# A change to a kernel

A Trainium2 kernel in Tile. Each change is traced through the code before it is run; then its result is given, and at the end why.

## The inputs

From the reference program:

~~~python
D_MODEL = 1024
BATCH = 1
SEQ = 1024
DEPTH = 1
CHUNK = 64
N_MEM = 256
NORM_EPS = 1e-6
RW_HEAD = 64
RW_HEADS = D_MODEL // RW_HEAD
RW_WIDTH = RW_HEADS * RW_HEAD
RW_DECAY_RANK = 64
RW_ICLR_RANK = 64
RW_GATE_RANK = 160
RW_LN_EPS = 64e-5
RW_COLS = 3 * RW_WIDTH + RW_DECAY_RANK + RW_ICLR_RANK + RW_GATE_RANK
RW_SPLITS = (RW_WIDTH, 2 * RW_WIDTH, 3 * RW_WIDTH,
             3 * RW_WIDTH + RW_DECAY_RANK,
             3 * RW_WIDTH + RW_DECAY_RANK + RW_ICLR_RANK)
HG_KEY = 128
HG_HEADS = D_MODEL // HG_KEY
HG_VAL = D_MODEL // HG_HEADS
HG_WIDTH = HG_HEADS * HG_KEY
HG_VWIDTH = HG_HEADS * HG_VAL
HG_COLS = 2 * HG_WIDTH + 2 * HG_VWIDTH
HG_SPLITS = (HG_WIDTH, 2 * HG_WIDTH, 2 * HG_WIDTH + HG_VWIDTH)
GATE_COLS = 2 * D_MODEL
IN_COLS = RW_COLS + HG_COLS + GATE_COLS
XA_HEADS = 4
XA_HEAD = D_MODEL // XA_HEADS
D_FF = ((8 * D_MODEL + 3 * 256 - 1) // (3 * 256)) * 256
kernel_name = 'rwkv7_hgrn2_griffin_merge_block'
_drawn_inputs = setup_inputs
def setup_inputs(seed: int = 0) -> dict:
    key = jax.random.key(seed)
    ks = iter(jax.random.split(key, 32))
    L, D = DEPTH, D_MODEL
    def nrm(shape, scale):
        return scale * jax.random.normal(next(ks), shape, jnp.float32)
    def gain(shape):
        return 1.0 + nrm(shape, 0.02)
    return {
        'x': nrm((BATCH, SEQ, D), 1.0),
        'mem': nrm((BATCH, N_MEM, D), 1.0),
        'norm_mix_g': gain((L, D)),
        'w_in': nrm((L, D, IN_COLS), D ** -0.5),
        'rw_mu': jax.random.uniform(next(ks), (L, RW_COLS), jnp.float32),
        'rw_w0': -1.0 + nrm((L, RW_WIDTH), 0.5),
        'rw_w2': nrm((L, RW_DECAY_RANK, RW_WIDTH), 0.5 * RW_DECAY_RANK ** -0.5),
        'rw_a0': nrm((L, RW_WIDTH), 0.1),
        'rw_a2': nrm((L, RW_ICLR_RANK, RW_WIDTH), 0.5 * RW_ICLR_RANK ** -0.5),
        'rw_g2': nrm((L, RW_GATE_RANK, RW_WIDTH), RW_GATE_RANK ** -0.5),
        'rw_k_k': 0.85 + nrm((L, RW_WIDTH), 0.02),
        'rw_k_a': gain((L, RW_WIDTH)),
        'rw_r_k': nrm((L, RW_HEADS, RW_HEAD), 0.1),
        'rw_ln_w': gain((L, RW_WIDTH)),
        'rw_ln_b': nrm((L, RW_WIDTH), 0.02),
        'hg_lb_logits': nrm((L + 1, HG_WIDTH), 0.5),
        'hg_norm_g': gain((L, HG_VAL)),
        'w_out': nrm((L, D, D), D ** -0.5),
        'norm_xa_g': gain((L, D)),
        'norm_mem_g': gain((L, D)),
        'xa_wq': nrm((L, D, D), D ** -0.5),
        'xa_wk': nrm((L, D, D), D ** -0.5),
        'xa_wv': nrm((L, D, D), D ** -0.5),
        'xa_wo': nrm((L, D, D), D ** -0.5),
        'norm_ffn_g': gain((L, D)),
        'ffn_w1': nrm((L, D, D_FF), D ** -0.5),
        'ffn_w3': nrm((L, D, D_FF), D ** -0.5),
        'ffn_w2': nrm((L, D_FF, D), D_FF ** -0.5),
        'norm_final_g': gain((D,)),
    }
def setup_inputs(seed=0):
    import zlib
    import numpy as np
    out = dict(_drawn_inputs(seed))
    spreads = {}
    factors = {'norm_mix_g': 3.561,
     'rw_w2': 2.93,
     'rw_a0': 3.72,
     'rw_k_k': 64.0,
     'rw_k_a': 8.0,
     'rw_ln_w': 64.0,
     'rw_ln_b': 64.0,
     'hg_lb_logits': 2.853,
     'hg_norm_g': 21.666,
     'norm_xa_g': 8.0,
     'norm_mem_g': 8.0,
     'norm_ffn_g': 22.387,
     'norm_final_g': 7.475}
    for name, (base, spread) in spreads.items():
        noise = np.random.default_rng([zlib.crc32(name.encode()), seed]).standard_normal(out[name].shape)
        drawn = base * np.exp(spread * noise) if base else spread * noise
        out[name] = __import__('jax').numpy.asarray(drawn.astype(out[name].dtype))
    for name, factor in factors.items():
        out[name] = (out[name] * factor).astype(out[name].dtype)
    return out
~~~

## The kernel

This version passes the check below. Parts that the changes do not touch are left out, as marked.

~~~python
import math
from contextlib import ExitStack
import concourse.bass as bass
import concourse.tile as tile
from concourse import mybir
from concourse.masks import make_identity
from concourse._compat import with_exitstack
F32 = mybir.dt.float32
F32R = mybir.dt.float32r
AF = mybir.ActivationFunctionType
ALU = mybir.AluOpType
AX = mybir.AxisListType
PSUM = bass.MemoryType.PSUM
DRAM = bass.MemoryType.DRAM
P = 128
D = 1024
S = 1024
KT = D // P
HALF = 512
# ... lines 20 to 25 left out
HGC = 4096
class Pace:
    QUEUES = (("tensor", "PE"), ("scalar", "ACT"), ("vector", "DVE"), ("gpsimd", "POOL"), ("sync", "SP"))
    def __init__(self):
        self.free = {name: 0.0 for _, name in self.QUEUES}
        self.done, self.read, self.used, self.place = {}, {}, {}, {}
        self.held = set()
# ... lines 33 to 39 left out
            def tile(self, shape, dtype, **kw):
                t = pool.tile(shape, dtype, **kw)
                b = kw.get("bufs", bufs)
                ring = pace.rings.setdefault((name, kw.get("tag", kw["name"])), (b, []))[1]
                if len(ring) >= b:
                    pace.place[t.name] = pace.used.get(ring[-b], 0.0)
                ring.append(t.name)
                return t
# ... lines 48 to 53 left out
    def scratch(self, pool, shape, tag, bufs):
        return pool.tile(shape, F32, tag=tag, name=tag, bufs=bufs)
# ... lines 56 to 58 left out
    def drop(self, *ts):
        for t in ts:
            self.held.remove(t.name)
# ... lines 62 to 66 left out
    def switches(self, func):
        return func is not None and func != self.table
# ... lines 69 to 85 left out
    def note(self, e, op, a, kw):
# ... lines 87 to 89 left out
        start = max([self.free[e], self.place.get(aps[0].name, 0.0)] + [self.done.get(x.name, 0.0) for x in aps[1:]])
        late = 0.1
        if op == "dma_start":
# ... lines 93 to 97 left out
            self.landings.append(self.dma + 1.1)
            late = self.landings[-1] - start - took
        elif e == "PE":
            took, late = self.matmul(aps, op), 0.25
        elif e == "ACT":
# ... lines 103 to 107 left out
        elif e == "DVE":
# ... lines 109 to 112 left out
        elif e == "POOL":
            if kw.get("op") == ALU.pow:
                took = self.port(e, start, 0.47 + 0.156 * n, False)
            elif op == "memset":
# ... lines 117 to 120 left out
        self.free[e] = end = start + took
# ... lines 122 to 127 left out
    def port(self, e, start, took, keeps):
# ... lines 129 to 132 left out
        if keeps:
            self.shared[e].append((start, start + took))
        return took
    def matmul(self, aps, op):
        left, right = (aps[2], aps[1]) if op == "transpose" else (aps[1], aps[2])
        cols = math.prod(right.shape[1:])
        rows, outs = (next(t for t in (32, 64, 128) if t >= n) for n in (right.shape[0], math.prod(left.shape[1:])))
# ... lines 140 to 148 left out
def tile_trunk(ctx, tc, x, mem, norm_mix_g, w_in, rw_mu, rw_w0, rw_w2, rw_a0, rw_a2, rw_g2,
               rw_k_k, rw_k_a, rw_r_k, rw_ln_w, rw_ln_b, hg_lb_logits, hg_norm_g, w_out,
               norm_xa_g, norm_mem_g, xa_wq, xa_wk, xa_wv, xa_wo,
# ... lines 152 to 169 left out
    def load_vectors(pool):
# ... lines 171 to 175 left out
        at = 0
        for name, src, n in (("mu", rw_mu[0], RWC), ("w0", rw_w0[0], D), ("a0", rw_a0[0], D), ("kk", rw_k_k[0], D),
                             ("ka", rw_k_a[0], D), ("rk", rw_r_k[0].rearrange("h k -> (h k)"), D),
                             ("lb0", hg_lb_logits[0], D), ("lb1", hg_lb_logits[1], D), ("xa", norm_xa_g[0], D),
                             ("ffn", norm_ffn_g[0], D), ("mem", norm_mem_g[0], D)):
            VI[name] = at
            r = n // P
            nc.sync.dma_start(out=rows[at:at + r, :], in_=src[0:r * P].rearrange("(r c) -> r c", c=P))
            at += r
            if n % P:
                for a in range(3):
                    nc.sync.dma_start(out=rows[at:at + 1, 32 * a:32 * a + 32], in_=src[r * P:n].unsqueeze(0))
                at += 1
    def vectors(rows, psp):
# ... lines 190 to 197 left out
        nc.vector.tensor_tensor(lbm[:, 1, :], lg0, lbm[:, 0, :], op=ALU.subtract)
        nc.vector.tensor_tensor(lbm[:, 2, :], lg1, lbm[:, 0, :], op=ALU.subtract)
# ... lines 200 to 224 left out
    def split(hi, lo, src, hi_eng="act", lo_eng="pool"):
        if hi_eng == "act":
            nc.scalar.activation(hi, src, AF.Copy)
        else:
            nc.vector.tensor_copy(hi, src)
        e = nc.gpsimd if lo_eng == "pool" else nc.vector
        e.tensor_tensor(lo, src, hi.bitcast(F32), op=ALU.subtract)
    def load_split(pool, src, k0, n, hi, lo, step, bufs, alt=False, **eng):
        s3 = src.rearrange("(k p) c -> p k c", p=P)
        kt = s3.shape[1]
        for k in range(0, kt, step):
            raw = pool.tile([P, step, n], F32, tag="wraw", name="wraw", bufs=bufs)
            nc.sync.dma_start(out=raw, in_=s3[:, k:k + step, :])
            if alt:
                eng = dict(lo_eng=("pool", "dve")[k // step % 2])
            split(hi[:, k0 + k:k0 + k + step, :], lo[:, k0 + k:k0 + k + step, :], raw, **eng)
    def mm3(ps, ah, al, bh, bl, first, last):
        nc.tensor.matmul(ps, ah, bh, start=first, stop=False)
        nc.tensor.matmul(ps, ah, bl, start=False, stop=False)
        nc.tensor.matmul(ps, al, bh, start=False, stop=last)
    def normalize(src, pool, junk=None):
        n = len(src)
        ss = pool.tile([P, 3, 8], F32, tag="ss", name="ss", bufs=2)
        if junk is None:
            junk = pool.tile([P, D], mybir.dt.bfloat16, tag="junk", name="junk", bufs=1)
        for i in range(n):
            nc.scalar.activation(junk, src[i], AF.Square, accum_out=ss[:, 0, i:i + 1])
        rstd(ss[:, 2, 0:n], ss[:, 0, 0:n], ss[:, 1, 0:n], n, 1.0 / D, EPS)
        for i in range(n):
            nc.vector.tensor_scalar(src[i], src[i], ss[:, 2, i:i + 1], None, op0=ALU.mult)
    def transpose_split(src, g, hi, lo, tsl, psp, tag="tr", k0=0, kn=KT):
        n = len(src)
        for k in range(k0, k0 + kn):
            pt = psp.tile([P, HALF], F32, tag=tag, name="pt")
            for i in range(n):
                nc.tensor.transpose(pt[:, i * P:(i + 1) * P], src[i][:, k * P:(k + 1) * P], ident)
            h, l, pt = hi[:, k - k0, tsl], lo[:, k - k0, tsl], pt[:, 0:n * P]
            if g is None:
                nc.scalar.activation(h, pt, AF.Copy)
                nc.vector.tensor_tensor(l, pt, h.bitcast(F32), op=ALU.subtract)
            else:
                nc.scalar.activation(h, pt, AF.Copy, scale=vc(g, k))
                nc.vector.scalar_tensor_tensor(l, pt, vc(g, k), h.bitcast(F32), op0=ALU.mult, op1=ALU.subtract)
    def load_tokens(pool, src, t0, n):
        ts4 = []
        for i in range(t0, t0 + n):
            t = pool.tile([P, D], F32, tag="h", name="tok")
            nc.sync.dma_start(out=t, in_=src[i * P:(i + 1) * P, :])
            ts4.append(t)
        return ts4
    def scratch(name, shape):
        return dram.tile(shape, F32, name=name)
    yd = scratch("y_d", [KT, NHALF, P, HALF])
    ard = scratch("ar_d", [8, NHALF, P, 8, P])
    bkd = scratch("bk_d", [8, NHALF, P, 8, P])
    vd_ = scratch("v_d", [S, D])
    zd = scratch("z_d", [2, S // P, P, HALF])
    gd = scratch("g_d", [KT, NHALF, P, HALF])
    yad = scratch("ya_d", [S, D])
    sad = scratch("sa_d", [KT, NHALF, P, HALF])
    sbd = scratch("sb_d", [KT, NHALF, P, HALF])
    NM = mem.shape[1]
    NMT = NM // P
    md = scratch("m_d", [2, 2, P, 4 * NM])
    kd = scratch("k_d", [2, P, KT, NM])
    tok3 = lambda ap, h, c0, n: ap[h * HALF:(h + 1) * HALF, c0:c0 + n].rearrange("(i p) f -> p i f", p=P)
    mix = ctx.enter_context(ExitStack())
    upool = mix.enter_context(tpool(name="upool", bufs=1))
    uh = upool.tile([P, KT, S], F32R, name="uh")
    ul = upool.tile([P, KT, S], F32R, name="ul")
    eLall = upool.tile([P, 8, NHALF, 8], F32, name="eLall")
    wpool = mix.enter_context(tpool(name="w_in", bufs=2))
    def load_w(col, n=P):
        hi = wpool.tile([P, KT, P], F32R, tag="whi", name="whi")
        lo = wpool.tile([P, KT, P], F32R, tag="wlo", name="wlo")
        load_split(wpool, w_in[0, :, col:col + n], 0, n, hi[:, :, 0:n], lo[:, :, 0:n], 4, 2, alt=True)
        return hi, lo
    U8 = mybir.dt.uint8
    C = 128
    rst = const.tile([P, HALF], mybir.dt.bfloat16, name="rst128")
    gnc = const.tile([P, 1], F32, name="gnc")
    mk = {h: const.tile([P, P], U8, name=f"mk{h}") for h in (0, 4)}
    def hgrn_constants(pool):
        nc.gpsimd.memset(rst, 1.0)
        nc.gpsimd.memset(rst.rearrange("p (c t) -> p c t", t=C)[:, :, 0:1], 0.0)
        nc.sync.dma_start(out=gnc, in_=hg_norm_g[0].unsqueeze(1))
        same = {}
        for m in (1, 8, 4):
            d = same[m] = pool.tile([P, P], F32, name=f"same{m}")
            nc.gpsimd.memset(d, 1.0)
# ... lines 315 to 325 left out
        nc.vector.tensor_tensor(diff, same[8], same[4], op=ALU.subtract)
        nc.vector.tensor_tensor(mk[4], diff, same[1], op=ALU.mult)
        nc.vector.tensor_tensor(diff, same[4], same[8], op=ALU.subtract)
        nc.vector.tensor_scalar(diff, diff, 1.0, None, op0=ALU.add)
        nc.vector.tensor_tensor(mk[0], diff, same[1], op=ALU.mult)
    def project_fm(pool, w, h, n=P, tag="proj"):
        ps = pool.tile([P, HALF], F32, tag=tag, name="pproj")
        sl = slice(h * HALF, (h + 1) * HALF)
        for k in range(KT):
            mm3(ps[0:n, :], w[0][:, k, 0:n], w[1][:, k, 0:n], uh[:, k, sl], ul[:, k, sl], k == 0, k == KT - 1)
        return ps
    def project_tm(ps, w, i):
        ts_ = slice(i * P, (i + 1) * P)
        for k in range(KT):
            mm3(ps, uh[:, k, ts_], ul[:, k, ts_], w[0][:, k, :], w[1][:, k, :], k == 0, k == KT - 1)
    def rw_prep(rctx):
        cp = rctx.enter_context(tpool(name="rp_c", bufs=1))
        fp = rctx.enter_context(tpool(name="rp_f", bufs=2))
        pp = rctx.enter_context(tpool(name="rp_p", bufs=3, space=PSUM))
        pz = rctx.enter_context(tpool(name="rp_z", bufs=3, space=PSUM))
        pt_ = rctx.enter_context(tpool(name="rp_t", bufs=1, space=PSUM))
        def shifted(dst, w, mui, h, carry, n=P):
            ps = project_fm(pp, w, h, n)
# ... lines 349 to 353 left out
            nc.scalar.activation(m[0:n, 1:HALF + 1], ps[0:n], AF.Copy, scale=vc("mu", mui)[0:n])
# ... lines 355 to 358 left out
        rst64 = cp.tile([P, HALF], mybir.dt.bfloat16, name="rst64")
        nc.gpsimd.memset(rst64, 1.0)
        nc.gpsimd.memset(rst64.rearrange("p (c t) -> p c t", t=64)[:, :, 0:1], 0.0)
        lw = cp.tile([P, S], F32R, tag="xh", name="lw")
        la = cp.tile([P, S], F32R, tag="xl", name="la")
        LR = ((lw, slice(0, 64), slice(64, 128)), (la, slice(64, 128), slice(0, 64)))
        cl = cp.tile([P, 3], F32, name="cl")
        def lora(w, h):
# ... lines 367 to 371 left out
            for t, own, other in LR:
                split(t[own, sl], low[own, :], lo_x[own, :])
                nc.sync.dma_start(out=t[other, sl].bitcast(F32), in_=low[own, :].bitcast(F32))
        cols = [c for j in range(D // P) for c in (D + j * P, j * P, 2 * D + j * P)] + [3 * D + 128]
        ahead, tiles = [], {}
        def column():
            if cols:
                ahead.append(load_w(cols.pop(0)))
            return ahead.pop(0)
        def tile_inputs(j):
            w2r = fp.tile([P, 2, P], F32, tag="w2r", name="w2r", bufs=1)
            for n, w2 in enumerate((rw_w2, rw_a2)):
# ... lines 384 to 387 left out
            nc.scalar.activation(w2h, w2r, AF.Copy)
            for n, (_, own, _) in enumerate(LR):
                nc.gpsimd.tensor_tensor(w2l[own, :], w2r[own, n, :], w2h[own, n, :].bitcast(F32), op=ALU.subtract)
# ... lines 391 to 395 left out
            for n, mui in enumerate((8 + j, j, 16 + j)):
                if j == n == 0:
                    ahead.append(load_w(cols.pop(0)))
# ... lines 399 to 404 left out
        def factors(j, h):
# ... lines 406 to 412 left out
            for n, (dst, bias) in enumerate(((sg, "w0"), (aa, "a0"))):
                t, own, _ = LR[n]
                ps = pz.tile([P, HALF], F32, tag="z", name="pza")
                nc.tensor.matmul(ps, w2h[:, n, :], t[:, sl], start=True, stop=False)
                nc.tensor.matmul(ps, w2l[own, :], t[own, sl], start=False, stop=True)
# ... lines 418 to 432 left out
            AR = fp.tile([P, 8, 3, 64], F32, tag="AR", name="AR")
# ... lines 434 to 436 left out
            nc.gpsimd.tensor_tensor(AR[:, :, 1, :], c8(r), E[:, :, 1:65], op=ALU.mult)
            for hh in range(2):
                hs = slice(64 * hh, 64 * hh + 64)
                nc.vector.tensor_tensor(AR[hs, :, 2 * hh, :], c8(ka)[hs], E[hs, :, 0:64], op=ALU.mult)
                nc.sync.dma_start(out=ard[j, h, hs, :, :],
                                  in_=AR[hs, :, hh:hh + 2, :].rearrange("p c a t -> p c (a t)"))
# ... lines 443 to 465 left out
            nc.scalar.activation(Vt, pv, AF.Copy)
# ... lines 467 to 476 left out
        with tpool(name="a0", bufs=2) as a0:
            flat = lambda t: t.rearrange("p c t -> p (c t)")
            bk = [flat(fp.tile([P, 8, P], F32, tag="BK", name="tok")) for _ in range(2)]
            ar = [fp.tile([P, 8, 3, 64], F32, tag="AR", name="tok").rearrange("p c a t -> p (c a t)")[:, 0:D]
                  for _ in range(2)]
            vz = [flat(fp.tile([P, 2, HALF], F32, tag="VZ", name="tok")) for _ in range(2)]
            xs = bk + ar + [a0.tile([P, D], F32, tag="h", name="tok") for _ in range(2)] + \
                [cp.tile([P, S], F32, tag="yh", name="tok"), vz[0]]
# ... lines 485 to 490 left out
            gm, rows = next(lv)
            normalize(xs[0:2], a0, junk)
            normalize(xs[2:4], a0, junk)
            w = load_w(3 * D)
            load_x(4, 5, 6, 7)
            next(inputs)
            next(lv, None)
# ... lines 498 to 505 left out
            next(inputs)
            lora(w, 1)
            ms = [flat(fp.tile([P, 8, P], F32, tag="BK", name="tok")) for _ in range(NMT)]
# ... lines 509 to 511 left out
            for n in range(2):
                m = [a0.tile([P, 4, NM], F32R, tag="h", name="mTs") for _ in range(2)]
                transpose_split(ms, "mem", *m, slice(0, NM), pz, "z", k0=4 * n, kn=4)
# ... lines 515 to 517 left out
        consts = hgrn_constants(cp)
# ... lines 519 to 536 left out
        w3 = tuple(wpool.tile([P, KT, P], F32R, tag=tg, name=tg) for tg in ("whi", "wlo"))
# ... lines 538 to 540 left out
        def gate_weights(c):
            cs = slice(c * HALF, (c + 1) * HALF)
            raw = fp.tile([P, HALF], F32, tag="k", name="g2r", bufs=4)
# ... lines 544 to 547 left out
            raw = fp.tile([P, HALF], F32, tag="k", name="g2r", bufs=4)
# ... lines 549 to 578 left out
                    ps = pp.tile([P, HALF], F32, tag="proj", name="pg")
# ... lines 580 to 582 left out
                        gt = fp.tile([P, 2, HALF], F32, tag=("AR", "VZ")[jj % 2], name="gt")
# ... lines 584 to 610 left out
    def mixing(mctx):
        pace = Pace()
        gp = pace.pool(mctx, tpool, name="hg_f", bufs=1)
        jp = pace.pool(mctx, tpool, name="rc_j", bufs=2)
        cp = pace.pool(mctx, tpool, name="mx_c", bufs=1)
# ... lines 616 to 619 left out
        pp = pace.pool(mctx, tpool, name="mx_pp", bufs=2, space=PSUM)
        ph = pace.pool(mctx, tpool, name="mx_ph", bufs=1, space=PSUM)
        wp = pace.wrap(wpool, "w_in", 2)
# ... lines 623 to 633 left out
        pk = cp.tile([P, 4, 16], U8, name="pk")
# ... lines 635 to 641 left out
        at = 0
        procs = []
        locks, flags = set(), set()
        SLOTS = 8
        def on(engine, *tiles, first=0, room=(), over=(), cond=None, func=None, prio=0.0):
            return engine, tiles, first, room, cond, func, prio, over
        def pe(*tiles, **kw):
            return on("PE", *tiles, **kw)
        def start(gen):
            p = [gen, None, len(started)]
            started.append(p)
            procs.append(p)
            resume(p)
# ... lines 655 to 659 left out
        def due(p):
            _, tiles, first, room, cond, _, _, over = p[1]
# ... lines 662 to 665 left out
        def lock(name):
            return lambda: name not in locks
        def either(took=0.7):
            d, g = pace.free["DVE"] + took, pace.free["POOL"] + 1.2 * took
            return nc.vector if d <= g else nc.gpsimd
# ... lines 671 to 679 left out
        NJ = 2 * (S // P)
        PERIOD = 41
        steps = [0] * (NJ + 2)
# ... lines 683 to 696 left out
        def job(n):
# ... lines 698 to 700 left out
            AR = ARs[n % 2]
# ... lines 702 to 709 left out
            for b, c4 in enumerate((slice(0, 4), slice(4, 8))):
                yield pe(BK, AR, first=PERIOD * n, room=W2,
                         cond=lambda: n < 1 or ((n < 2 or (steps[n - 2] >= 6 and ("py", n - 2) in flags)) and ("Ad", n - 1) in flags))
# ... lines 713 to 833 left out
            Z = states[n]
# ... lines 835 to 928 left out
        def values(n, i, j0):
            yield on("SP", room=((jp, "Z", 1),), cond=lambda: n < 2 or steps[n - 2] >= 6)
            Z = states[n] = jp.tile([P, 8, 2, 64], F32, tag="Z", name="Z")
# ... lines 932 to 949 left out
        def merge(j, h):
# ... lines 951 to 954 left out
            else:
                tags, pool = ("zb", "msa", "msb"), fp
                yield on("SP", yad, sad, sbd, prio=1, room=tuple((fp, t, 1) for t in tags),
                         cond=lambda: not {"merge", "zb"} & locks)
# ... lines 959 to 989 left out
        room = lambda tag, n=1: ((gp, tag, n),)
        act = nc.scalar.activation
        NU = KT
        hstate = {}
        cs = [slice(c * C, (c + 1) * C) for c in range(4)]
        X = [{} for _ in range(NU)]
        def ev_k(j, h, ps):
# ... lines 997 to 1004 left out
        def ev_q(j, h, ps):
# ... lines 1006 to 1013 left out
        def ev_s(j, h, ps):
# ... lines 1015 to 1021 left out
        def ev_g(j, h, ps):
# ... lines 1023 to 1030 left out
        def ev(name):
            def f(j, h, ps):
                yield on("ACT", ps, prio=-1, room=room("td"))
                t = X[j][name, h] = TD(name)
                act(t, ps, AF.Copy)
                pace.drop(ps)
                flags.add((name, j, h))
            return f
        def logs(j):
            yield on("ACT", func=AF.Ln, cond=lambda: ("k", j, 0) in flags and ("k", j, 1) in flags)
# ... lines 1041 to 1049 left out
        def ivt(j):
            yield pe(cond=lambda: ("it", j, 0) in flags and hstate.get("done", 0) >= NHALF * j)
            iv = X[j]["iv"] = gp.tile([P, 8, P], F32, tag="iv", name="iv")
            for h in range(NHALF):
                yield pe(cond=lambda: ("it", j, h) in flags)
                it = X[j]["it", h]
                yield pe(it, room=W1)
                pt = pace.hold(pw.tile([P, 4, P], F32, tag="w", name="piv"))
                for i in range(4):
                    nc.tensor.transpose(pt[:, i, :], it[:, i * P:(i + 1) * P], ident)
                pace.drop(it)
                yield on("ACT", pt, prio=-1)
                act(iv[:, 4 * h:4 * h + 4, :], pt, AF.Copy)
                pace.drop(pt)
                flags.add(("iv", j, h))
        def ev_sa(j, h, ps):
            yield on("SP", room=room("td", 2))
# ... lines 1067 to 1074 left out
            yield on("SP", t)
            spill(j, h, "s", t)
        mT = []
        def memory():
            yield on("SP", room=((jp, "SR", 2), (jp, "BKT", 2)), cond=lambda: steps[NJ - 1] >= 6)
            for tag in ("SR", "BKT"):
                mT.extend(jp.tile([P, 4, NM], F32R, tag=tag, name="mT") for _ in range(2))
            for n, t in enumerate(mT):
                nc.sync.dma_start(out=t.bitcast(F32).rearrange("p k t -> p (k t)"), in_=md[n // 2, n % 2])
            flags.add("mem")
        def ev_key(j, _, ps):
            tags = (("Se", "R"), ("TD", "UD"))[j % 2]
            yield on("DVE", ps, room=[(fp, t, 1) for t in tags], prio=-1)
            hi, lo = (fp.tile([P, NM], F32R, tag=t, name=f"key{n}") for n, t in enumerate(tags))
            nc.vector.tensor_copy(hi, ps[:, 0:NM])
            nc.vector.tensor_tensor(lo, ps[:, 0:NM], hi.bitcast(F32), op=ALU.subtract)
            pace.drop(ps)
            yield on("SP", lo)
            for n, t in enumerate((hi, lo)):
                nc.sync.dma_start(out=kd[n, :, j, :], in_=t.bitcast(F32))
        def level(j, h, hh, M):
# ... lines 1096 to 1102 left out
            either().tensor_tensor(m3[:, :, 0:hh], ref, b3[:, :, 0:hh], op=ALU.subtract)
            either().tensor_tensor(m3[:, :, hh:], b3[:, :, hh:], ref, op=ALU.subtract)
# ... lines 1105 to 1107 left out
            either().tensor_tensor(m3[:, :, 0:hh], m3[:, :, 0:hh], k3[:, :, 0:hh], op=ALU.mult)
            either().tensor_tensor(m3[:, :, hh:], m3[:, :, hh:], q3[:, :, hh:], op=ALU.mult)
            flags.add(("m", j, h, hh))
        def blocks(j, h, M):
# ... lines 1112 to 1115 left out
            nc.vector.tensor_tensor(d.rearrange("p (n t) -> p n t", t=4), b4,
                                    b4[:, :, 1:2].to_broadcast([P, HALF // 4, 4]), op=ALU.subtract)
# ... lines 1118 to 1123 left out
            either(1.0).tensor_tensor(qb, qb, q, op=ALU.mult)
            yield on("POOL", kb, k)
            either(1.0).tensor_tensor(kb, kb, k, op=ALU.mult)
            flags.add(("m", j, h, 0))
        def state(j, h, M):
# ... lines 1129 to 1138 left out
            either(1.0).tensor_tensor(M["qe"], q, eb, op=ALU.mult)
            pace.drop(eb)
            yield on("DVE", kh, k)
            either(1.0).tensor_tensor(kh, kh, k, op=ALU.mult)
# ... lines 1143 to 1149 left out
            act(khT, pkh, AF.Copy)
            pace.drop(pkh)
            yield pe(cond=lambda: ("iv", j, h) in flags)
# ... lines 1153 to 1160 left out
            for c in range(nS):
                Sn = gp.tile([P, C], F32, tag="S", name="Sh", bufs=5)
                if S0[-1] is None:
# ... lines 1164 to 1166 left out
                S0.append(Sn)
# ... lines 1168 to 1170 left out
        def hgrn(j, h):
            yield pe(cond=lambda: hstate.get("done", 0) == NHALF * j + h
# ... lines 1173 to 1178 left out
            yield pe(cond=lambda: ("m", j, h, 0) in flags)
# ... lines 1180 to 1187 left out
            for hh in (8, 16, 32, 64):
                yield pe(cond=lambda: ("m", j, h, hh) in flags)
# ... lines 1190 to 1201 left out
            yield pe(cond=lambda: ("m", j, h, 4) in flags)
            yield pe(M[4], room=W1)
            flags.add(("free", j, h))
# ... lines 1205 to 1211 left out
            yield pe(cond=lambda: "S" in M and (j + h == 0 or ("yn", j, h) in flags))
            S0, qe, iv = M["S"], M["qe"], X[j]["iv"]
            yield pe(sc, qe, iv, *[s for s in S0[0:4] if s is not None])
            po = ph.tile([P, 4, C], F32, tag="o", name="poh")
            for c in range(4):
                nc.tensor.matmul(po[:, c, :], sc[:, c, :], iv[:, 4 * h + c, :], start=True, stop=S0[c] is None)
                if S0[c] is not None:
# ... lines 1219 to 1221 left out
            yield on("ACT", po)
            for c in range(4):
                junk = gp.tile([P, C], mybir.dt.bfloat16, tag="junkh", name="junkh")
                act(junk, po[:, c, :], AF.Square, accum_out=st[:, 0, c:c + 1])
            yield on("DVE", st)
            nc.vector.tensor_scalar(st[:, 1, :], st[:, 0, :], 1.0 / C, EPS, op0=ALU.mult, op1=ALU.add)
            yield on("POOL", st)
            nc.gpsimd.tensor_tensor(st[:, 2, :], st[:, 1, :], nhalf[:, 0:4], op=ALU.pow)
            yield on("DVE", st)
            y = gp.tile([P, 4, C], F32, tag="yn", name="yn")
            nc.vector.tensor_tensor(y, po, st[:, 2, :].unsqueeze(2).to_broadcast([P, 4, C]), op=ALU.mult)
            yield pe(cond=lambda: ("sb", j, h) in flags)
            yield pe(y, room=W1)
            pt = pace.hold(pw.tile([P, 4, C], F32, tag="w", name="pyb"))
            for c in range(4):
                nc.tensor.transpose(pt[:, c, :], y[:, c, :], ident)
            flags.add(("yn", j + h, 1 - h))
            sb = X[j]["sb", h]
            yield on("DVE", pt, sb, prio=-1)
            nc.vector.scalar_tensor_tensor(sb, pt.rearrange("p c t -> p (c t)"), gnc, sb, op0=ALU.mult, op1=ALU.mult)
            pace.drop(pt)
            yield on("SP", sb)
# ... lines 1244 to 1256 stand in the diff
            step = KT // SLOTS if h is not None else 2
            slots += [(u, k, k + step) for k in range(0, KT, step)]
        total = len(slots)
        W = {}
# ... lines 1261 to 1283 stand in the diff
            if at == total:
                return False
            u, k0, k1 = slots[at]
            c, j, h, f = units[u]
            if c not in W:
                return False
            w = W[c]
            if k0 == 0:
                room = pace.space(pp, "proj", 1)
# ... lines 1293 to 1300 stand in the diff
                    ps, b = running[:, 0:NM], [t[:, k % 4, :] for t in mT[k // 4::2]]
                else:
                    ps, b = running, [t[:, k, h * HALF:(h + 1) * HALF] for t in (uh, ul)]
                for n, (x, y) in enumerate(((0, 0), (1, 0), (0, 1))):
                    nc.tensor.matmul(ps, w[x][:, k, :], b[y], start=k + n == 0, stop=k + n == KT + 1)
            at += 1
            if k1 == KT:
                start(f(j, h, running))
            return True
# ... lines 1310 to 1317 stand in the diff
            for j in range(NU):
                start(logs(j))
                start(ivt(j))
                for h in range(NHALF):
                    start(hgrn(j, h))
            stuck = since = 0
            while procs or at < total:
                now = pace.free["PE"]
                moved = False
                idle = set()
                while True:
                    e = min((e for e in ("SP", "ACT", "DVE", "POOL") if e not in idle and pace.free[e] <= now + LEAD),
                            key=pace.free.get, default=None)
                    if e is None:
                        break
                    c = [(d + 2 * p[1][6] + (1.3 if e == "ACT" and pace.switches(p[1][5]) else 0.0), p[2], p)
                         for p in procs if p[1][0] == e for d in (due(p),) if d is not None and d <= now + 0.1]
                    if c:
                        resume(min(c)[2])
                        moved, idle = True, set()
                    else:
                        idle.add(e)
                c = [(d + 2 * p[1][6], p[2], p) for p in procs if p[1][0] == "PE" for d in (due(p),)
                     if d is not None and d <= now]
# ... lines 1342 to 1344 left out
                elif project():
                    since, moved = since + 1, True
                elif c:
                    resume(min(c)[2])
                    since, moved = 0, True
                if not moved:
                    pace.free["PE"] = now + 0.1
# ... lines 1352 to 1358 left out
    h1d = dram.tile([S, D], F32, name="h1_d")
    h2d = dram.tile([S, D], F32, name="h2_d")
    FF = ffn_w1.shape[2]
    FT = FF // P
    HF, HK = FT // 2, KT // 2
    early_d = scratch("early_d", [2, HK, P, HALF])
    ssq = const.tile([P, 4, 4], F32, name="ssq")
    act1 = ctx.enter_context(tpool(name="act1", bufs=1))
    def act(pool):
        return tuple(pool.tile([P, KT, HALF], F32R, tag=n, name=n) for n in ("ah", "al"))
    def attention_block(xctx):
        wp = xctx.enter_context(tpool(name="xa_w", bufs=6))
# ... lines 1371 to 1377 left out
        pt_ = xctx.enter_context(tpool(name="xa_t", bufs=2, space=PSUM))
        pp = xctx.enter_context(tpool(name="xa_p", bufs=3, space=PSUM))
        px = xctx.enter_context(tpool(name="xa_x", bufs=3, space=PSUM))
        W = 256
        def load_w(src, col, lo_eng=None, queue=nc.sync):
            s3 = src[0, :, col:col + W].rearrange("(k p) c -> p k c", p=P)
            w = []
            for k in range(0, KT, 2):
                raw = rp.tile([P, 2, W], F32, tag="wraw", name="wraw")
                queue.dma_start(out=raw, in_=s3[:, k:k + 2, :])
                hi, lo = (wp.tile([P, 2, W], F32R, tag=n, name=n) for n in ("whi", "wlo"))
                split(hi, lo, raw, lo_eng=lo_eng or ("pool", "dve")[k // 2 % 2])
                w += [(hi[:, n, :], lo[:, n, :]) for n in range(2)]
            return w
        Kh = kp.tile([P, KT, NM], F32R, name="Kh")
        Kl = kp.tile([P, KT, NM], F32R, name="Kl")
        Vh = vp.tile([P, NMT, D], F32R, name="Vh")
        Vl = vp.tile([P, NMT, D], F32R, name="Vl")
        mT = [act1.tile([P, 2, 4, NM], F32R, tag=n, name="mT") for n in ("ah", "al")]
        with tc.high_priority(4000):
            w0 = load_w(xa_wv, 0, "pool", nc.scalar)
            for e in range(2):
                nc.scalar.dma_start(out=mT[e].bitcast(F32).rearrange("p n k t -> p n (k t)"),
                                    in_=md[e].rearrange("n p t -> p n t"))
        for c in range(D // W):
            w = load_w(xa_wv, c * W) if c else w0
            ps = pp.tile([P, NMT, W], F32, tag="proj", name="pvv")
            for t in range(NMT):
                for k in range(KT):
                    mm3(ps[:, t, :], *(m[:, k // 4, k % 4, t * P:(t + 1) * P] for m in mT), *w[k], k == 0, k == KT - 1)
            h = Vh[:, :, c * W:(c + 1) * W]
            nc.scalar.activation(h, ps, AF.Copy)
            nc.vector.tensor_tensor(Vl[:, :, c * W:(c + 1) * W], ps, h.bitcast(F32), op=ALU.subtract)
        for n, t in enumerate((Kh, Kl)):
            nc.sync.dma_start(out=t.bitcast(F32), in_=kd[n])
        def add_project(a, w, src, halves, ss=None, beside=iter(())):
            hs = []
            for c in range(D // W):
                ww = load_w(w, c * W)
                for i2 in range(2 * halves.start, 2 * halves.stop):
                    if c == 0:
                        hs += load_tokens(hp, src, 2 * i2, 2)
                    ps = pp.tile([P, 2, W], F32, tag="proj", name="pw")
                    for n in range(2):
                        i = 2 * i2 + n
                        ah, al = a[i // 4]
                        ts_ = slice((i % 4) * P, (i % 4 + 1) * P)
                        for k in range(KT):
                            mm3(ps[:, n, :], ah[:, k, ts_], al[:, k, ts_], *ww[k], k == 0, k == KT - 1)
                    for n in range(2):
                        o = hs[2 * i2 + n - 4 * halves.start][:, c * W:(c + 1) * W]
                        nc.vector.tensor_tensor(o, ps[:, n, :], o, op=ALU.add)
                        if ss is not None:
                            junk = sp.tile([P, D], mybir.dt.bfloat16, tag="junk", name="junkw", bufs=1)[:, 0:W]
                            nc.scalar.activation(junk, o, AF.Square, accum_out=ss[:, 2 * i2 + n - 4 * halves.start, c:c + 1])
                    if c > 1 or c == 1 and i2 % 2:
                        next(beside, None)
            return hs
        def early_blocks(hs, hi, lo):
            sums = act2.tile([P, KT, HALF], F32, tag="ah", name="sums")
            for k in range(HK):
                pts = []
                for kk in (k, k + HK):
                    pts.append(pt_.tile([P, HALF], F32, tag="tr", name="pt"))
# ... lines 1442 to 1444 left out
                h, l, g = hi[:, k, :], lo[:, k, :], vc("ffn", k + HK)
                nc.scalar.activation(b12, pts[0], AF.Copy, scale=vc("ffn", k))
                nc.scalar.activation(h, pts[1], AF.Copy, scale=g)
                nc.vector.scalar_tensor_tensor(s1, pts[1], g, b12, op0=ALU.mult, op1=ALU.add)
                nc.vector.scalar_tensor_tensor(l, pts[1], g, h.bitcast(F32), op0=ALU.mult, op1=ALU.subtract)
                split(hi[:, k + HK, :], lo[:, k + HK, :], s1)
# ... lines 1451 to 1455 left out
        for h in range(NHALF):
            a = act((act0, act1)[h])
            for k in range(KT):
                raw = hp.tile([P, HALF], F32, tag="h", name="yraw")
                nc.sync.dma_start(out=raw, in_=yd[k, h])
                split(a[0][:, k, :], a[1][:, k, :], raw, lo_eng="pool" if k % 2 else "dve")
            yT.append(a)
        hs = add_project(yT, w_out, x[0], range(NHALF))
        xaT = []
        for h in range(NHALF):
# ... lines 1466 to 1470 left out
            xaT.append(a)
        oT = []
        HD = 256
        def weights(h, hd):
            w = load_w(xa_wq, hd * HD)
            qh = hp.tile([P, 2, HALF], F32R, tag="h", name="qh")
            ql = hp.tile([P, 2, HALF], F32R, tag="h", name="ql")
            for t in range(2):
                ps = pp.tile([P, HALF], F32, tag="proj", name="pq")
                for k in range(KT):
                    mm3(ps, w[k][0][:, t * P:(t + 1) * P], w[k][1][:, t * P:(t + 1) * P],
                        xaT[h][0][:, k, :], xaT[h][1][:, k, :], k == 0, k == KT - 1)
                nc.scalar.activation(qh[:, t, :], ps, AF.Copy)
                nc.vector.tensor_tensor(ql[:, t, :], ps, qh[:, t, :].bitcast(F32), op=ALU.subtract)
                yield
            p = hp.tile([P, 4, NM], F32, tag="h", name="p")
            st = sp.tile([P, 3, 4], F32, tag="sm", name="sm")
            for i2 in range(2):
                ps = px.tile([P, 2, NM], F32, tag="x", name="psc")
                for n in range(2):
                    ts_ = slice((2 * i2 + n) * P, (2 * i2 + n + 1) * P)
                    for t in range(2):
                        mm3(ps[:, n, :], qh[:, t, ts_], ql[:, t, ts_], Kh[:, 2 * hd + t, :], Kl[:, 2 * hd + t, :],
                            t == 0, t == 1)
                mx = st[:, 0, 2 * i2:2 * i2 + 2]
                nc.vector.tensor_reduce(mx.unsqueeze(2), ps, axis=AX.X, op=ALU.max)
                nc.vector.tensor_scalar(mx, mx, -1.0 / 16, None, op0=ALU.mult)
                for n in range(2):
                    i = 2 * i2 + n
                    nc.scalar.activation(p[:, i, :], ps[:, n, :], AF.Exp, scale=1.0 / 16, bias=st[:, 0, i:i + 1],
                                         accum_out=st[:, 1, i:i + 1])
            nc.vector.reciprocal(st[:, 2, :], st[:, 1, :])
            for i in range(4):
                nc.vector.tensor_scalar(p[:, i, :], p[:, i, :], st[:, 2, i:i + 1], None, op0=ALU.mult)
            yield p
        def attended(o, hd, p):
            pTh = hp.tile([P, NMT, HALF], F32R, tag="h", name="pTh")
            pTl = hp.tile([P, NMT, HALF], F32R, tag="h", name="pTl")
            for mt in range(NMT):
# ... lines 1510 to 1512 left out
                nc.scalar.activation(pTh[:, mt, :], pt, AF.Copy)
                nc.vector.tensor_tensor(pTl[:, mt, :], pt, pTh[:, mt, :].bitcast(F32), op=ALU.subtract)
            yield
            for t in range(2):
                ps = px.tile([P, HALF], F32, tag="x", name="po")
                fs = slice(hd * HD + t * P, hd * HD + (t + 1) * P)
                for mt in range(NMT):
                    mm3(ps, Vh[:, mt, fs], Vl[:, mt, fs], pTh[:, mt, :], pTl[:, mt, :], mt == 0, mt == NMT - 1)
                oh = o[0][:, 2 * hd + t, :]
                nc.scalar.activation(oh, ps, AF.Copy)
                nc.vector.tensor_tensor(o[1][:, 2 * hd + t, :], ps, oh.bitcast(F32), op=ALU.subtract)
        prev = None
        for h in range(NHALF):
            for hd in range(D // HD):
                wt = weights(h, hd)
                next(wt)
                if prev:
                    next(prev)
                next(wt)
                if prev:
                    next(prev, None)
                if hd == 0:
                    oT.append(act((act2, act0)[h]))
                prev = attended(oT[h], hd, next(wt))
        for _ in prev:
# ... lines 1538 to 1551 left out
    wp = ctx.enter_context(tpool(name="f_w", bufs=1))
    pp = ctx.enter_context(tpool(name="f_p", bufs=8, space=PSUM))
    hd = scratch("hid_d", [FT, NHALF, P, HALF])
    def raw(src, k, c, kn, cn):
        t = wp.tile([P, kn, cn], F32, tag="wraw", name="wraw", bufs=10)
        nc.sync.dma_start(out=t, in_=src[0, k * P:(k + kn) * P, c:c + cn].rearrange("(k p) c -> p k c", p=P))
        return t
    def operand(t, name):
        if isinstance(t, tuple):
            return t
        hi, lo = (wp.tile(list(t.shape), F32R, tag=n, name=n + name, bufs=7) for n in ("wh", "wl"))
        split(hi, lo, t)
        return hi, lo
    def psum(name):
        return pp.tile([P, HALF], F32, tag="p", name=name)
    def product(name, a, b):
        ps = psum(name)
        for k in range(HK):
            mm3(ps, a[0][:, k, :], a[1][:, k, :], *b[k], k == 0, k == HK - 1)
        return ps
    def blocks():
        return [[fp.tile([P, HALF], F32, tag=t, name=f"h{t}", bufs=4 if t == "s" else 2) for t in ts] for ts in (("u2", "u3"), ("c", "s"))
                for _ in range(2)]
    B = {n: [(fa[0][:, k, :], fa[1][:, k, :]) for k in range(e, e + HK)] for n, e in (("B22", 0), ("S1", HK))}
    tt = nc.vector.tensor_tensor
    def late_blocks():
        hn = [[ring.tile([P, HALF], F32, tag="tl", name="hn") for _ in range(2)] for _ in range(4)]
        b12, s1 = ([ring.tile([P, HALF], F32, tag="th", name=n) for _ in range(HK)] for n in ("b12", "s1"))
# ... lines 1580 to 1584 left out
        rstd(ss[:, 3, 0:4], ss[:, 0, 0:4], ss[:, 2, 0:4], 4, 1.0 / D, EPS)
# ... lines 1586 to 1593 left out
        th, tl = ({n: [ring.tile([P, HALF], F32R, tag=t, name=t[1] + n) for _ in range(HK)] for n in names}
# ... lines 1595 to 1598 left out
        for k in range(HK):
            pts = []
            for c in range(2):
                pts.append(psum("pth"))
                for i in range(4):
                    nc.tensor.transpose(pts[c][:, i * P:(i + 1) * P], hn[i][c][:, k * P:(k + 1) * P], ident)
            for n, c in (("B11", 0), ("B21", 1)):
                nc.scalar.activation(th[n][k], pts[c], AF.Copy, scale=vc("ffn", k + c * HK))
                stt(tl[n][k], pts[c], vc("ffn", k + c * HK), th[n][k].bitcast(F32), op0=ALU.mult, op1=ALU.subtract)
            t = {n: fp.tile([P, HALF], F32, tag=g, name=f"f{n}") for n, g in (("S3", "u3"), ("S2", "u2"), ("S4", "c"))}
            stt(t["S3"], pts[0], vc("ffn", k), b12[k], op0=ALU.mult, op1=ALU.subtract)
            stt(t["S2"], pts[0], vc("ffn", k), s1[k], op0=ALU.mult, op1=ALU.subtract)
# ... lines 1611 to 1625 left out
    def weights(f):
        return [[raw(w, k, (f + e) * P, HK, P) for e in (0, HF) for k in (0, HK)] for w in WS]
    def early_operands(A):
        T1, T4 = [], []
        for a11, a12, a21, a22 in A:
            tt(a21, a21, a11, op=ALU.subtract)
            T1.append(operand(a21, "T1"))
        for a11, a12, a21, a22 in A:
            tt(a22, a21, a22, op=ALU.subtract)
            tt(a12, a22, a12, op=ALU.add)
            T4.append(operand(a12, "T4"))
        return T1, T4
    def early_products(f, T1, T4):
        for name, T, b in (("P5", T1, "S1"), ("P4", T4, "B22")):
            for n in range(2):
                t = kept[f, name, n] = fp.tile([P, HALF], F32, tag="kept", name=name, bufs=8)
                nc.scalar.activation(t, product(name, T[n], B[b]), AF.Copy)
    def products(f, A):
        U2, U3, P7, T1 = [], [], [], []
        for n in range(2):
            ps = product("P1", operand(A[n][0], "11"), B["B11"])
            U2.append(fp.tile([P, HALF], F32, tag="u2", name="U2"))
# ... lines 1648 to 1654 left out
        for a11, a12, a21, a22 in A:
            T1.append(wp.tile([P, HK, P], F32, tag="wraw", name="T1", bufs=10))
# ... lines 1657 to 1663 left out
        for n in range(2):
            ps = product("P6", operand(A[n][0], "T2"), B["S2"])
            U3.append(fp.tile([P, HALF], F32, tag="u3", name="U3"))
# ... lines 1667 to 1697 left out
    ILAST = 3
    for h in range(NHALF):
# ... lines 1700 to 1715 left out
        for c in range(2):
# ... lines 1717 to 1719 left out
            for n, f in enumerate(order):
                w2.append(operand(raw(ffn_w2, f, c * HALF, 1, HALF), "2"))
                if n < FT - ILAST:
                    steps = [(i, n) for i in range(4)]
                elif n == FT - 1:
                    steps = [(i, g) for i in range(4) for g in range(FT - ILAST, FT)]
                else:
                    steps = []
# ... lines 1728 to 1759 left out
def kernel(**inputs):
# ... lines 1761 to 1767 left out
    for name in _INS:
        a = _np.ascontiguousarray(inputs[name])
        arrays[f"in_{name}_dram"] = a
        args.append(nc.dram_tensor(f"in_{name}_dram", a.shape, _mybir.dt.from_np(a.dtype), kind="ExternalInput").ap())
# ... lines 1772 to 1776 left out
~~~

## The check

Each version is built for the chip and then run in the instruction-level simulator with its race detector on. The run must end, and the outputs must be finite and agree with the reference within bounds. A version can fail by a data race, a semaphore race, a deadlock, NaN or inf, wrong values, a read of memory that it has not written, or a refusal by the build. The simulator fills memory that was never written with NaN and refuses most reads of bytes that still belong to an earlier tile. Tile gives a tile its slot at its first write; tiles of one tag take their slots in the order in which the code first writes them, while other ready work may be reordered; a deadlock over slots is found when the kernel is built.

## Change 1, to the kernel above

~~~diff
--- before.py
+++ after.py
@@ -1244,13 +1244,25 @@
             spill(j, h, "b", sb)
             flags.add(("out", j, h))
         units, sets, slots, begin = [], [], [], []
+        keys = iter(range(KT))
+        def key():
+            j = next(keys)
+            sets.append((xa_wk, j * P))
+            units.append((len(sets) - 1, j, None, ev_key))
         for j in range(NU):
-            for col, f in ((D, ev_k), (0, ev_q), (2 * D, ev("it")), (3 * D, ev_s), (HGC + D, ev_g), (HGC, ev_sa)):
+            for n, (col, f) in enumerate(((D, ev_k), (0, ev_q), (2 * D, ev("it")), (3 * D, ev_s), (HGC + D, ev_g), (HGC, ev_sa))):
+                if j == NU - 1 and n > 1:
+                    key()
                 sets.append((w_in, RWC + col + j * P))
                 units += [(len(sets) - 1, j, h, f) for h in range(NHALF)]
-        for j in range(KT):
-            sets.append((xa_wk, j * P))
-            units.append((len(sets) - 1, j, None, ev_key))
+        for _ in range(KT - 4):
+            key()
+        home, before = [], {}
+        for c, (src, col) in enumerate(sets):
+            own = src is xa_wk and col // P % 2
+            home.append(f"AR{col // P // 2 % 2}" if own else "w")
+            back = [b for b in range(c) if home[b] == home[c]]
+            before[c] = back[-1] if own and back else back[-2] if not own and len(back) > 1 else None
         for u, (c, j, h, f) in enumerate(units):
             if c == len(begin):
                 begin.append(len(slots))
@@ -1261,23 +1273,36 @@
         def weights(c):
             src, col = sets[c]
             s3 = src[0, :, col:col + P].rearrange("(k p) c -> p k c", p=P)
-            yield on("SP", prio=-2, room=((wp, "wraw", 2),), cond=lock("raw"))
-            locks.add("raw")
-            raws = []
+            key = src is xa_wk
+            if key:
+                yield on("SP", prio=-2, room=((jp, "Z", 1),), cond=lambda: steps[NJ - 1] >= 6)
+                raw = jp.tile([P, KT, P], F32, tag="Z", name="wraw")
+                nc.sync.dma_start(out=raw, in_=s3)
+                raws = [raw[:, 0:4, :], raw[:, 4:8, :]]
+            else:
+                yield on("SP", prio=-2, room=((wp, "wraw", 2),), cond=lock("raw"))
+                locks.add("raw")
+                raws = []
+                for k in (0, 4):
+                    raws.append(wp.tile([P, 4, P], F32, tag="wraw", name="wraw", bufs=2))
+                    nc.sync.dma_start(out=raws[-1], in_=s3[:, k:k + 4, :])
+            free = 0 if before[c] is None else begin[before[c] + 1]
+            room = ((wp, "whi", 1), (wp, "wlo", 1)) if home[c] == "w" else ((cp, home[c], 1),)
             for k in (0, 4):
-                raws.append(wp.tile([P, 4, P], F32, tag="wraw", name="wraw", bufs=2))
-                nc.sync.dma_start(out=raws[-1], in_=s3[:, k:k + 4, :])
-            for k in (0, 4):
-                yield on("ACT", raws[k // 4], prio=-2, room=((wp, "whi", 1), (wp, "wlo", 1)) if k == 0 else (),
-                         cond=lambda: c < 1 or at >= begin[c - 1])
-                if k == 0:
+                yield on("ACT", raws[k // 4], prio=-2, room=room if k == 0 else (), first=free)
+                if k == 0 and home[c] == "w":
                     hi = wp.tile([P, KT, P], F32R, tag="whi", name="whi")
                     lo = wp.tile([P, KT, P], F32R, tag="wlo", name="wlo")
+                elif k == 0:
+                    t = cp.tile([P, 2, KT, P], F32R, tag=home[c], name="wkey")
+                    hi, lo = t[:, 0], t[:, 1]
                 act(hi[:, k:k + 4, :], raws[k // 4], AF.Copy)
                 yield on("POOL", hi, prio=-2)
-                nc.gpsimd.tensor_tensor(lo[:, k:k + 4, :], raws[k // 4], hi[:, k:k + 4, :].bitcast(F32), op=ALU.subtract)
+                e = either() if key else nc.gpsimd
+                e.tensor_tensor(lo[:, k:k + 4, :], raws[k // 4], hi[:, k:k + 4, :].bitcast(F32), op=ALU.subtract)
             W[c] = hi, lo
-            locks.remove("raw")
+            if not key:
+                locks.remove("raw")
         running = None
         def project():
             nonlocal at, running
@@ -1293,8 +1318,11 @@
                 if room is None or max(pace.ready(t) for t in w) > now or room > now or \
                         h is None and ("mem" not in flags or max(pace.ready(t) for t in mT) > now):
                     return False
-                if at == begin[c] and c + 2 < len(sets):
-                    start(weights(c + 2))
+                if at == begin[c]:
+                    more = [c for c in range(len(sets)) if sets[c][0] is w_in and c not in asked]
+                    if more:
+                        asked.add(more[0])
+                        start(weights(more[0]))
                 running = pace.hold(pp.tile([P, HALF], F32, tag="proj", name="pproj"))
             for k in range(k0, k1):
                 if h is None:
@@ -1310,8 +1338,12 @@
         LEAD = 0.4
         RUN = 3
         with tc.manual_schedule(engines=ORDERED):
+            asked = {0, 1}
             for c in range(2):
                 start(weights(c))
+            for c in range(len(sets)):
+                if sets[c][0] is xa_wk:
+                    start(weights(c))
             for n in range(NJ):
                 start(job(n))
             start(memory())
~~~

### Trace

1. The hunks in order.
 - Unit list: `key()` appends `(xa_wk, j * P)`, four times inside j = 7 and four times at the end. `home` gives odd keys the cp tags AR0/AR1 and everything else the `whi`/`wlo` ring. `before` names the set whose storage is reused.
 - `weights`: a key takes one 4 KiB raw tile from jp tag "Z" and no "raw" lock. The ACT gate becomes `first=free`, odd keys take `wkey` in cp, and the subtraction may go to DVE.
 - `project`: each new set starts the next unasked `w_in` loader.
 - Start: loaders 0 and 1, then all eight key loaders, before the jobs and `memory()`.

2. Set numbers. Tiles j = 0..6 give sets 0..41. For j = 7: 42 (k), 43 (q), 44 = key 0, 45 (it), 46 = key 1, 47 (s), 48 = key 2, 49 (g), 50 = key 3, 51 (sa), then 52..55 = keys 4..7. `next(keys)` runs 4 + 4 = 8 times, equal to KT. A `w_in` set has 2 x 8 = 16 slots and a key 4. Thus begin[42] = 672, begin[43] = 688, begin[44] = 704, begin[45] = 708, begin[46] = 724, begin[47] = 728, and the total is 800. Units come in set order, so `if c == len(begin)` stays right.

3. Does `before` free the right storage? For set 44 the w list ends in 42, 43, so back[-2] = 42 and free = begin[43] = 688. Set 45 follows 43 (704), 47 follows 44 (708), 48 follows 45 (724), 52 follows 49 (begin[50]). For early sets free = begin[c - 1], the old condition. Set 46 (AR0) and set 50 (AR1) have None, hence 0; 53 follows 46 and 55 follows 50. `before[c] + 1` is at most c, so the index is in range. Closed by the list.

4. Is every `w_in` loader started? asked = {0, 1}; begin[0] starts 2, begin[42] starts 45, begin[43] starts 47, begin[44] starts 49, begin[45] starts 51. The comprehension's `c` has its own scope, and `asked` is set before `project` runs. Closed.

5. Shapes. Z is [P, 8, 2, 64] F32 = 4096 B; the key's raw is [P, 8, 128] F32 = 4096 B. `wkey` is 2 x 8 x 128 x 4 = 8192 B. The lines that create `ARs` are left out, so neither their size nor their tag can be compared. The new subtraction reads SBUF and writes SBUF, legal on VectorE and GpSimd, and all operands start at partition 0, so the quadrant hang does not arise. Whether step 6 of job 15 ends its use of AR1 lies in unprinted lines. A key reaches `wkey` only after `steps[NJ - 1] >= 6`, the same point that `memory()` uses for SR and BKT.

6. The matmuls of an early key. `ev_key` takes fp tags Se/R or TD/UD with a room test, and `project` waits for the "mem" flag. `kd` is written for each j once and read in the attention. Ordering is Tile's. Nothing wrong follows from the printed lines.

7. The Z ring. jp has bufs=2. Eight loaders wait at
 `yield on("SP", prio=-2, room=((jp, "Z", 1),), cond=lambda: steps[NJ - 1] >= 6)`.
 Question: what keeps a third raw from being issued before the first has been read? In the old code that was `cond=lock("raw")`, removed only after the POOL subtractions had been issued. The new key branch adds no lock, no `pace.hold` and no count. The body of `pace.space` is left out. What is printed is a time model, `pace.place[t.name] = pace.used.get(ring[-b], 0.0)`, with an explicit `held` set for tiles that must not be replaced. The old lock beside a room test, and `values` pairing its Z room with a steps condition, both indicate that room alone does not wait for reads not yet issued. Under that reading a new Z tile is admitted when the previous DMA is modelled as landed.

8. First trips. When steps[15] reaches 6, keys 44 and 46 take both Z slots. `memory()` has prio 0, but the third key waits for a modelled landing, so the `mT` loads can come in between. Raw 44 lands, and key 48 issues its DMA. Raw 46 is converted at once if AR0 is free, and key 50 follows. Ring order is 44, 46, 48, 50. Key 52 sees ring[-2] = 48 and needs only the modelled landing of raw 48, a few microseconds later.

9. Who frees Z for key 52? With 48 and 50 in the two slots, a slot becomes free after the ACT copies and the subtractions of raw 48 or of raw 50. Key 50's reads can be issued early (free = 0), so raw 50's slot may serve 52. Key 53 then needs another slot. Raw 52 cannot be read before begin[50], and raw 48 not before 724. So with AR0 still held by 46 (key 53 waits for begin[47] = 728), the two Z slots are filled by raws 48 and 52, and the DMA of 53 waits on SP for raw 48. This adds to step 8: the blocking entry is 52 or 53, depending on whether raw 50's reads can finish without anything that stands behind 52's DMA, and not one fixed key.

10. What stands behind that DMA on SP? Set 47's loader starts at 688 and waits for the "raw" lock, which 45 holds until its conversion; 45's ACT is gated by 704. So the raw DMAs of 47 are issued after 704. Set 49's come later still, after 47 releases the lock (47's ACT is gated by 708). The surplus key DMAs have prio -2 like these, have been waiting since step 6 of job 15, and have lower process numbers than the late `w_in` loaders. If step 6 comes after 704, `project` stalls at 704 for W[44], and the keys still get about 20 slots of time before 724.

11. Can the reader of raw 48 get through? Its ACT copy is issued at 724 or later, while 47's copies (gate 708) stand before it in the ScalarE queue if their raws are issued in time. The schedule is manual and ordered, and the Trainium skill's PSUM page states that ScalarE's queue is strict FIFO. Then: the surplus key DMA waits for raw 48's reads; those stand behind 47's copies in ACT; these need 47's raw DMA, which stands behind the surplus key DMA on SP. If 47's raws do slip in earlier, a similar circle may form through other SP DMAs that stand behind the blocked one, if evictions or the matmuls before begin[46] depend on them. That second circle rests partly on unprinted sizes.

12. Could it appear as stale data instead? Tile makes each new tile wait for the release of the old one, so no byte is overwritten early. The cycle is over slots and queue order, and the build finds it.

13. Weighing. Indices, gates, shapes and loader starts close. The fault met first is the missing guard on Z raws: eight loaders for two slots, with readers gated as late as begin[54], put DMAs into the SP queue that wait for reads depending on later SP DMAs. It rests on `pace.space` not counting unread tiles, which the old lock supports but no printed line proves. The forecast is a deadlock found at build time; the second possibility is a pass, should room cover unread tiles.

Verdict before the run: it deadlocks (chance of passing: 34 in 100).

### Result

The version deadlocked.

~~~text
DeadlockException: Deadlock detected!
Tile wraw_15659 (needed by I-15660, InstDMACopy from kernel.py::76) is waiting for a slot of tag 'Z' of pool 'rc_j' (bufs=2); all of that tag's slots are held by wraw_15396, wraw_15545.
If the tiles on a line above must be live at the same time, raise bufs= for their tag or give some of them another tag.
  line 1805, in kernel: with _tile.TileContext(nc) as tc:
~~~

## Trying a fix

Steps 7 and 9 found this: `wraw_15659`, needed by the DMA I-15660, is a key raw with no 'Z' slot in `rc_j` (bufs=2), because `wraw_15396` and `wraw_15545` still await reads. The repair admits another raw only after an outstanding one has all its reads issued.

~~~diff
--- before.py
+++ after.py
@@ -1271,4 +1271,5 @@
         total = len(slots)
         W = {}
+        unread = set()
         def weights(c):
             src, col = sets[c]
@@ -1276,5 +1277,6 @@
             key = src is xa_wk
             if key:
-                yield on("SP", prio=-2, room=((jp, "Z", 1),), cond=lambda: steps[NJ - 1] >= 6)
+                yield on("SP", prio=-2, room=((jp, "Z", 1),), cond=lambda: steps[NJ - 1] >= 6 and len(unread) < 2)
+                unread.add(c)
                 raw = jp.tile([P, KT, P], F32, tag="Z", name="wraw")
                 nc.sync.dma_start(out=raw, in_=s3)
@@ -1302,5 +1304,7 @@
                 e.tensor_tensor(lo[:, k:k + 4, :], raws[k // 4], hi[:, k:k + 4, :].bitcast(F32), op=ALU.subtract)
             W[c] = hi, lo
-            if not key:
+            if key:
+                unread.remove(c)
+            else:
                 locks.remove("raw")
         running = None
~~~

With at most two entries in `unread`, every third raw DMA follows the issued copies and subtractions of one earlier raw, so its slot wait points backwards. Waiting key loaders share one condition and likely enter in set order, and each conversion gate is at most `begin[c]`, so no later key is needed first. Z stays at two slots and no bytes are added. The remaining risk is the reuse of AR0, AR1 and the `ev_key` tags, whose other uses are partly left out; a pass is favoured. Chance of passing: 72 in 100.

The patched version passed the check.

The run confirms that limiting unread key raws to two cures the fault in the check; the patched version was not run on a chip. It gives up no part of the change. Loader entry in set order rests partly on the left-out `due`. In the forecast "every third raw DMA" is wrong: the limit binds each key raw from the third on. The AR0, AR1 and `ev_key` reuse passed, but its left-out uses stay unseen.

## Why change 1 failed

In an ordered queue a DMA that asks for a new tile deadlocks when the reads that would free a slot of the ring depend on instructions behind that DMA. If the reads that free one slot are already issued, its slot wait points backwards. The rule comes from Tile's slot allocation under `manual_schedule`. Before the change `lock("raw")`, released only after both subtractions, kept a further raw from being asked for; the key branch dropped it.

On a chip. The build stops while the instructions are being ordered, so no program exists and nothing reaches a chip.

The trace in hindsight. The forecast was right, and steps 7 and 13 decided it. In step 9 the clause "with AR0 still held by 46 (key 53 waits for begin[47] = 728)" has no bearing on the Z slots, because that wait gates 53's ACT copy and not its DMA. Step 13 is false at "readers gated as late as begin[54]": the latest gate of a key is `begin[52]` = 784, for set 54, and the last key, set 55, has `begin[51]` = 768. The first result settles that room did not prevent the third request, and the patched version passed with a count of unread raws added beside that room. Steps 7 and 8 rested on the left-out `pace.space`; step 11's circle was a guess that neither the message nor the passing run names or refutes.

To carry over. When a change starts several loaders at once on a ring of few slots in a manually ordered schedule, check that something stops a further DMA until the reads of an earlier tile have been issued, or that those reads depend on nothing behind the DMA, above all where those reads carry a later gate than the DMA.
